# A change to a kernel

A Trainium2 kernel in raw Bass. Each change is traced through the code before it is run; then its result is given, and at the end why.

## The inputs

From the reference program:

~~~python
D_MODEL = 1024
BATCH = 1
SEQ = 256
DEPTH = 2
GRID_W = 64
CTX_LEN = 256
N_MIXERS = 3
N_MOD = 9
D_FF = 2816
MACARON_W = 0.5
NORM_EPS = 1e-6
NEG_INF = -1e9
DA_HEADS = 8
DA_HEAD_DIM = 64
DA_Q_BLOCK = 128
ROPE_BASE = 10000.0
ROPE_PAIRS = DA_HEAD_DIM // 4
NA_HEADS = 16
NA_HEAD_DIM = D_MODEL // NA_HEADS
NA_ROWS = 8
NA_COLS = 16
RW_HEAD = 64
RW_HEADS = D_MODEL // RW_HEAD
RW_DECAY_LORA = 64
RW_AAA_LORA = 64
RW_GATE_LORA = 160
RW_LN_EPS = 64e-5
RMS_EPS = 1e-6
Q_BLOCK = 128
MLA_HEADS = 4
MLA_NOPE = 64
MLA_ROPE = 32
MLA_V = 64
MLA_Q_LORA = 256
MLA_KV_LORA = 128
MLA_WIDTH = MLA_HEADS * MLA_V
ROPE_THETA = 10000.0
GDN_HEADS = 4
GDN_DK = 128
GDN_DV = 128
GDN_CONV = 4
GDN_CHUNK = 64
GDN_WIDTH = GDN_HEADS * GDN_DV
MOBA_HEADS = 4
MOBA_DH = 64
MOBA_BLOCK = 256
MOBA_TOPK = 3
MOBA_WIDTH = MOBA_HEADS * MOBA_DH
T5_BUCKETS = 32
T5_MAX_DIST = 2048
MIX_WIDTH = MLA_WIDTH + GDN_WIDTH + MOBA_WIDTH
IN_COLS = sum(IN_SIZES)
_drawn_inputs = setup_inputs
def setup_inputs(seed=0):
    out = dict(first_inputs(seed))
    for name, value in second_inputs(seed + 1).items():
        if name != "x":
            out[name + "_2"] = value
    return out
def setup_inputs(seed=0):
    import zlib
    import numpy as np
    out = dict(_drawn_inputs(seed))
    spreads = {}
    factors = {'da_subln_g': 3.15,
     'na_rpb': 5.884,
     'norm_w_2': 6.126,
     'mla_q_norm_2': 8.0,
     'mla_kv_norm_2': 8.0,
     'gdn_norm_w_2': 8.0,
     't5_table_2': 3.663,
     'final_norm_w_2': 2.808}
    for name, (base, spread) in spreads.items():
        noise = np.random.default_rng([zlib.crc32(name.encode()), seed]).standard_normal(out[name].shape)
        drawn = base * np.exp(spread * noise) if base else spread * noise
        out[name] = __import__('jax').numpy.asarray(drawn.astype(out[name].dtype))
    for name, factor in factors.items():
        out[name] = (out[name] * factor).astype(out[name].dtype)
    return out
~~~

## The kernel

This version passes the check below. Parts that the changes do not touch are left out, as marked.

~~~python
from contextlib import ExitStack, contextmanager
import numpy as np
import concourse.bass as bass
from concourse import mybir
F32 = mybir.dt.float32
F32R = mybir.dt.float32r
ALU = mybir.AluOpType
ACT = mybir.ActivationFunctionType
AX = mybir.AxisListType
P = 128
D = 1024
DC = D // P
# ... lines 13 to 15 left out
LAYERS = 2
N_MOD = 9
F = 2816
FC = F // P
# ... lines 20 to 22 left out
ADA_N = 512
ADA_HEAD = 5
# ... lines 25 to 27 left out
GRID_W = 64
# ... lines 29 to 44 left out
def _constants():
    f = np.float32
    i = np.arange(P)
    parts = {}
# ... lines 49 to 90 left out
    kc = np.arange(GRID_W)
# ... lines 92 to 106 left out
    return np.ascontiguousarray(np.concatenate(list(parts.values()), axis=1))
# ... lines 108 to 110 left out
class Tally:
    def __init__(self):
        self.n, self.term = 0, None
    def up(self, k=1):
        self.n += k
        return self.now()
    def now(self):
        return self.n if self.term is None else self.term + self.n
# ... lines 119 to 129 left out
def repeat(eng, turns, *tallies):
    with eng.Fori(0, turns) as i:
        before = [t.n for t, _ in tallies]
        for t, per in tallies:
            t.term = i * per
            if isinstance(t, Banks):
                assert per % t.count == 0
                t.turn = i * (per // t.count)
        yield i
        for (t, per), b in zip(tallies, before):
            assert t.n - b == per, (t.n - b, per)
            t.term = None
            if isinstance(t, Banks):
                t.turn = None
            t.n = b + per * turns
def build(nc, A, out, const, tab_dram, rows_dram):
    with ExitStack() as ctx:
        def sb(name, shape):
            return ctx.enter_context(nc.sbuf_tensor(name, shape, F32))
        def sem(name):
            return ctx.enter_context(nc.semaphore(name))
        banks = ctx.enter_context(nc.psum_tensor("banks", [P, 8, 512], F32))
        psum = [banks[:, b, :] for b in range(8)]
# ... lines 153 to 168 left out
        gate2 = sb("gate2", [P, 2, 2])
        lams = sb("lams", [P, 8])
        warm = sb("warm", [P, 1])
        stat = sb("stat", [P, 2, 32])
        half = sb("half", [P, 2, T])
        rootR = ctx.enter_context(nc.sbuf_tensor("rootR", [P, 2, 2 * TT], F32R))
        identR = ctx.enter_context(nc.sbuf_tensor("identR", [P, P], F32R))
        with nc.sbuf_tensor("ada_buf", [P, 768 + DC * ADA_N], F32) as ada_buf:
            pass
        brev = sb("brev", [P, 5, SEQ])
        prob = sb("prob", [P, 2, 2, T])
        probT = sb("probT", [P, 2, TT, P])
        maskb = sb("maskb", [P, 2, SEQ])
        probn = sb("probn", [P, 2, T])
        negm = sb("negm", [P, 2, 2, 2])
        rsum = sb("rsum", [P, 2, 2, 2])
        t5w = sb("t5w", [33, 5])
        galog = sb("galog", [P, LAYERS, 2, GH])
        gs = sb("gs", [P, 16, GN])
        normsum = probn[:, 1, :]
        vraw = scratch[:, 0:4 * P].rearrange("p (a n) -> p a n", a=4)
# ... lines 190 to 195 stand in the diff
        sqh = ada_buf[:, 256:256 + T]
        sqx = scratch[:, DC * T:2 * DC * T].rearrange("p (k t) -> p k t", t=T)
        sums1 = maskb[:, 0, 0:8 * TT]
# ... lines 199 to 210 left out
        vtok = big[:, 16 * T:24 * T].rearrange("p (m n) -> p m n", n=D)
        adaw = [big[:, s * DC * ADA_N:(s + 1) * DC * ADA_N] for s in range(3)]
        adaw += [scratch[:, DC * ADA_N:2 * DC * ADA_N], ada_buf[:, 768:768 + DC * ADA_N],
                 yT[:, :, :].rearrange("p a b -> p (a b)")]
        adaw = [w.rearrange("p (k n) -> p k n", k=DC) for w in adaw]
        adak = [[w[:, k, :] for k in range(DC)] for w in adaw]
        ada_cols = [A["ada_w"][l].rearrange("(k p) n -> p k n", p=P) for l in range(LAYERS)]
# ... lines 218 to 260 left out
        hprob = probn[:, :, :].rearrange("p s (h n) -> p s h n", h=2)
# ... lines 262 to 274 left out
        rawb_first = sem("rawb_first")
        rawb_in = [sem(f"rawb_in{hh}") for hh in range(2)]
        ada_in = [sem(f"ada_in{s}") for s in range(ADA_HEAD + 1)]
# ... lines 278 to 283 stand in the diff
        ada_turned = sem("ada_turned")
        ada_added = sem("ada_added")
        mla_in = sem("mla_in")
# ... lines 287 to 307 left out
        vec_step = sem("vec_step")
# ... lines 309 to 496 left out
        HALF_W = STAT_W // 2
        TAIL = (FC - F0) * P
        STAGES = ["ffn00", "da", "ffn01", "ffn10", "na", "ffn11", "hy0", "hy1"]
# ... lines 500 to 506 stand in the diff
        DA_LEAD, DA_REST = 30, 32
        NA_LEAD, NA_REST = (29, 31), (30, 33)
        def da_unit(n):
            g, i = divmod(n + 8, 8)
# ... lines 511 to 513 left out
        def da_rot(n):
            g, i = da_unit(n)
            first = 4 if g == 0 else 2
            return (0, 2, 1, 3)[i - first] if i is not None and first <= i < first + 4 else None
        def da_head(n, after):
            h, r = divmod(n - 3 - after, 4)
            return h if r == 0 and 0 <= h < 8 else None
        def da_products():
            plan, uses, full, turn = {}, [0] * 8, 0, 0
            def take(key, bank=None, counted=1):
                nonlocal full, turn
                full += counted
                if bank is None:
# ... lines 527 to 547 left out
        GA, GA_USES = da_products()
# ... lines 549 to 567 left out
        NG, NG_USES = na_products()
# ... lines 569 to 577 left out
        def chunks_of(parts):
            return [dst[:, k - k0, :] for dst, k0, k1 in parts for k in range(k0, k1)]
        SIZES = []
        for st in run:
# ... lines 582 to 591 left out
        def _(sp):
            sp.dma_start(cst[:, 0:FIRST_TABLES], const[:, 0:FIRST_TABLES]).then_inc(const_in, 16)
            def ada_piece(m):
                n, s = HEAD_PIECE[m], HEAD_SLOT[m]
                sp.dma_start(adaw[s], ada_cols[0][:, :, n * ADA_N:(n + 1) * ADA_N]).then_inc(ada_in[s], 16)
# ... lines 597 to 607 left out
            def stream(n, parts):
# ... lines 609 to 613 left out
                if nblk.n == 0:
# ... lines 615 to 618 left out
                    sp.wait_ge(ada_full, 1)
# ... lines 620 to 711 left out
        def rep(ap, m):
            return bass.AP(tensor=ap.tensor, offset=ap.offset, ap=[ap.ap[0], [0, m], ap.ap[1]])
        def column(j, t):
            a = rootR[:, j, t:t + 1]
            return bass.AP(tensor=a.tensor, offset=a.offset, ap=[a.ap[0], [0, P]])
        def wide(ap, m):
            return bass.AP(tensor=ap.tensor, offset=ap.offset, ap=[ap.ap[0], ap.ap[1], [0, m]])
# ... lines 719 to 723 left out
        ident, flip, ones, upto = c("ident"), c("flip"), c("ones"), c("upto")
        STEPS = MLA_QK ** -0.5
        @block.tensor
# ... lines 727 to 733 stand in the diff
                    n = tl["ada"].now()
                    tl["ada"].up()
                    pe.wait_ge(landed, value)
                    if not isinstance(n, int) or n:
                        pe.wait_ge(ada_rows, n)
                for k in ks:
                    for j in range(4):
                        ins = mm(o[32 * j:32 * j + 32, 0:P], sc[:, k, :], w[k][:, j * P:j * P + P],
                                 start=(k == 0), stop=(k == DC - 1))
                if ks[-1] == DC - 1:
                    ins.then_inc(ada_full, 1)
            def ada_turn(o=psum[7]):
                n = tl["adat"].now()
                tl["adat"].up()
                pe.wait_ge(ada_rows, n + 1)
# ... lines 749 to 762 stand in the diff
            def bank(pool, frees):
                b, full, free = pool.take()
                if not (isinstance(free, int) and free == 0):
                    pe.wait_ge(frees[b - pool.first], free)
                return psum[b]
            def gbank():
                return bank(gemm, gemm_free)
            def sbank():
                return bank(small, small_free)
            def stats(groups, nt):
                o = sbank()
                for g, parts in enumerate(groups):
                    for t in range(nt):
                        for k, a in enumerate(parts):
                            ins = mm(o[:, g * nt + t:g * nt + t + STAT_W], a[:, t * P:t * P + P], ones[:, 0:STAT_W],
                                     start=(k == 0), stop=(k == len(parts) - 1))
                ins.then_inc(small_full, 1)
            def spread(n, o=None, full=small_full):
                pe.wait_ge(diag_ready, tl["diag"].up())
                o = sbank() if o is None else o
# ... lines 783 to 786 left out
            def own_stats():
                o = sbank()
                for k in (4, 5, 6, 7, None):
                    if k is None:
                        pe.wait_ge(sum_ready, tl["sum"].up())
# ... lines 792 to 801 left out
            def head_together(os, u0):
# ... lines 803 to 807 left out
                for k in range(DC):
# ... lines 809 to 817 left out
                    if k == 3:
                        head_mul(3)
                        pe.wait_ge(w_half, tl["half"].up())
# ... lines 821 to 825 left out
            def first_sums():
                pe.wait_ge(sum_ready, tl["sum"].up())
# ... lines 828 to 842 left out
            def postnorm(st, c0):
                total, last8 = triple(st, 0), triple(st, DC - 1)
# ... lines 845 to 858 left out
                for b in range(3):
                    pe.wait_ge(gemm_free[b], gemm.n // gemm.count)
                pe.wait_ge(sum_ready, tl["sum"].up())
                column_sums(0, total[:, 0], all_ones).then_inc(sums_full, 1)
# ... lines 863 to 865 left out
                pe.wait_ge(gemm_free[3], gemm.n // gemm.count)
# ... lines 867 to 880 left out
            def product3(o, parts):
                for n, (a, b, wait) in enumerate(parts):
                    if wait is not None:
# ... lines 884 to 899 left out
            def by_halves():
                pe.wait_ge(w_half, tl["half"].up())
                return [x[:, 0, :].rearrange("p (k n) -> p k n", k=DC) for x in (wh, wl)], (w_lo, tl["w"].up())
            def first_weights():
                w = weights(0, DC, 256)
                pe.wait_ge(w_half, tl["half"].up())
# ... lines 906 to 910 left out
            def out_proj(src, c0, kc, ready, r0, turned):
                def blocks(first):
                    for b in range(4):
                        w = weights(b % 2, kc, P)
                        product3(gbank()[:, 0:T - c0],
                                 [(both(w, k, slice(0, P)), both(src, k, slice(c0, T)),
                                   (ready, r0 + k + 1) if first and b == 0 else None)
                                  for k in range(kc)]).then_inc(gemm_full, 1)
# ... lines 919 to 925 left out
            def da_heads():
# ... lines 927 to 930 left out
                def ga(*key):
                    slot, before, _ = GA[key]
                    if before:
                        pe.wait_ge(ga_free[slot], before)
# ... lines 935 to 940 left out
                pe.wait_ge(ada_rows, tl["ada"].n)
                pe.wait_ge(ada_added, tl["ada"].n - 1)
# ... lines 943 to 1027 left out
            def na_heads():
# ... lines 1029 to 1032 left out
                def unit_bank(m):
                    slot, before, _ = NG["unit", m]
                    if before:
                        pe.wait_ge(ga_free[slot], before)
# ... lines 1037 to 1043 left out
                pe.wait_ge(ada_rows, tl["ada"].n)
                pe.wait_ge(ada_added, tl["ada"].n - 1)
                for m in NA_STEPS:
                    g, i = da_unit(m)
                    n, j = divmod(m, 2)
                    if m == NA_TURN:
                        slot, before, _ = NG["turn", m]
                        pe.wait_ge(ga_free[slot], before)
# ... lines 1052 to 1114 left out
            def hybrid(l):
# ... lines 1116 to 1129 left out
                def four(o, pairs):
                    for h in range(GH):
                        parts = pairs(h)
# ... lines 1133 to 1139 left out
                for tok in HY_PE:
                    kind, *at_ = tok
                    if kind == "W":
# ... lines 1143 to 1145 left out
                        if b == 0:
                            late = HY_BLOCKS[1]
                            w[n] = weights(0, DC, 256)
                            if l == 0:
                                pe.wait_ge(w_half, tl["half"].up())
# ... lines 1151 to 1156 left out
                            for k in range(DC):
# ... lines 1158 to 1160 left out
                                if l and k == DC // 2 - 2:
                                    pe.wait_ge(w_half, tl["half"].up())
# ... lines 1163 to 1205 left out
                    elif kind in ("Di", "Fd"):
# ... lines 1207 to 1209 left out
                        mm(o, ones, d, start=True, stop=True).then_inc(hg_full, 1)
# ... lines 1211 to 1217 left out
                    elif kind == "Cu":
                        pe.wait_ge(gate_set, l + 1)
                        o = take(*tok)
                        mm(o[:, 0:GN], upto, gs[:, 9, :], start=True, stop=True).then_inc(hg_full, 1)
# ... lines 1222 to 1304 left out
                    elif kind == "Md":
# ... lines 1306 to 1308 left out
                        mm(o[:, 0:SEQ], ones, d[:, 0:SEQ], start=True, stop=True).then_inc(hg_full, 1)
# ... lines 1310 to 1330 left out
                    elif kind == "Mv":
# ... lines 1332 to 1335 left out
                        mm(o, ckv[:, t * P:t * P + P], wukv[:, :], start=True, stop=True).then_inc(hg_full, 1)
# ... lines 1337 to 1391 left out
                    elif kind == "O":
                        b, j = at_
                        cols = slice(j * P, j * P + P)
# ... lines 1395 to 1406 left out
                        if b == 1:
                            pe.wait_ge(*((w_lo, tl["w"].up()) if j else (w_half, tl["half"].up())))
# ... lines 1409 to 1446 left out
            for st in run:
                c0, streams = shape_of(st)
                if st.startswith("ffn"):
                    u0 = tl["u"].n
                    tl["u"].up(DC * len(streams))
                    def gates(first, carries, halves=False):
                        for s in range(2):
                            if s and (carries or first and st != run[0]):
                                ada_turn()
                            if first and s == 0:
                                os = [gbank()[:, 0:T - c0] for a in range(3)]
                                if st == run[0]:
                                    made = head_together(os, u0)
                                else:
                                    made = together(os, first_weights(), lambda k: both(u2, k, slice(c0, T)),
                                                    [u0 + len(streams) * (k + 1) for k in range(DC)])
                                for ins in made:
# ... lines 1464 to 1470 left out
                            for a in range(1 if first else 0, 2):
                                o = gbank()
                                product3(o[:, 0:T - c0],
# ... lines 1474 to 1483 stand in the diff
                            gates(False, carries, True)
                        with repeat(pe, kc // 2 - (part == 0) - (c0 > 0), (gemm, 4), (tl["w"], 2), *ada) as i:
                            gates(False, carries)
                        if st == run[0] and part == 1:
# ... lines 1488 to 1491 left out
                            mm(o[0:5, 0:TAB], t5w[:, :], c("hot")[0:33, :], start=True, stop=True).then_inc(small_full, 1)
                        g0 = tl["g"].n
                        tl["g"].up(kc)
                        out_proj(g2, c0, kc, g_ready, g0, carries and part == 1)
# ... lines 1496 to 1528 left out
        def _(act):
            gemm, small = Banks(0, 4), Banks(4, 2)
            own = Tally()
            tl = {k: Tally() for k in ("h", "var", "n", "g", "gm", "sq", "negm", "probn", "pv", "o", "vh", "aa", "head",
                                       "yadd", "w0", "w1", "split", "ada", "p")}
            def do(ins, *signals):
                ins.then_inc(act_step, 1)
                act.wait_ge(act_step, own.up())
                for s in signals:
                    act.sem_inc(s, 1)
            A_ = nc.scalar.activation
            def product(pool=None):
                pool = pool or gemm
# ... lines 1542 to 1551 stand in the diff
                    for dst, k0, k1 in fill_parts(st, j):
                        act.dma_start(dst, ada_cols[l][:, k0:k1, c * ADA_N:(c + 1) * ADA_N]).then_inc(fill_in[j], 16)
            def fill_bank(to):
                return psum[0] if to in ("da", "na") else psum[6]
            def ada_out(o=psum[6], *free):
                n = tl["ada"].now()
                tl["ada"].up()
                act.wait_ge(ada_full, n + 1)
                if not isinstance(n, int) or n:
                    act.wait_ge(ada_turned, n)
                do(A_(adarow, o[:, 0:P], ACT.Copy), ada_rows, *free)
            def squares(ks):
                for k in ks:
                    act.wait_ge(h_ready, tl["h"].up())
                    A_(sqx[:, k, :], hT[:, k, :], ACT.Square).then_inc(sq_ready, 1)
            def scaled(l, sub, k, streams, src=None, *free):
                for s in streams:
                    a = slice(s * CTX, s * CTX + SEQ)
                    e = slice((s - streams[0]) * CTX, (s - streams[0]) * CTX + SEQ)
                    do(A_(yT[:, k, a], yT[:, k, a] if src is None else src[:, e], ACT.Copy,
# ... lines 1572 to 1587 left out
            def lead(s, n=SLOT):
                act.wait_ge(gemm_full, gemm.now())
# ... lines 1590 to 1600 left out
            def lead_front(a, e, ready):
# ... lines 1602 to 1604 left out
                act.wait_ge(gemm_full, gemm.now())
# ... lines 1606 to 1610 left out
            def lead_columns():
# ... lines 1612 to 1614 left out
                act.wait_ge(gemm_full, gemm.now())
# ... lines 1616 to 1622 left out
            def da_heads():
# ... lines 1624 to 1627 left out
                for n in DA_STEPS:
# ... lines 1629 to 1664 left out
                    if n == -4:
                        l, m = divmod(tl["ada"].n, N_MOD * D // ADA_N)
                        act.dma_start(adaw[-1], ada_cols[l][:, :, m * ADA_N:(m + 1) * ADA_N]).then_inc(ada_in[-1], 16)
# ... lines 1668 to 1718 left out
            def hybrid(l):
# ... lines 1720 to 1722 left out
                act.wait_ge(v_hyb, tl["vh"].up())
# ... lines 1724 to 1901 left out
            do(A_(sc[:, :, 0], vec[:, 0, V_CC:V_CC + DC], ACT.Silu))
            do(A_(sc[:, :, 1], vec[:, 0, V_C:V_C + DC], ACT.Silu), sc_ready)
# ... lines 1904 to 1913 left out
            for st in run:
                c0, streams = shape_of(st)
                if st in SUB:
# ... lines 1917 to 1919 left out
                    else:
                        shift(l, sub, [0, 1] if st == "na" else streams)
                    if st == run[0]:
# ... lines 1923 to 1928 stand in the diff
                    for part, kc in enumerate((F0, FC - F0)):
                        carries = st in ADA_STAGES
                        ada, n0 = [(tl["ada"], 1)] if carries else [], tl["ada"].n
                        alone = [c0 > 0 and part == 0, c0 > 0]
                        def gate_pair(i, first, last):
                            for s in range(2):
                                o, _ = product()
                                act.wait_ge(g_ready, tl["g"].now())
                                tl["g"].up()
                                do(A_(half[:, s, 0:w], o[:, 0:w], ACT.Silu), silu_ready)
                                gemm.up()
# ... lines 1940 to 1944 left out
                                do(A_(gR[:, 0, 2 * i + s:2 * i + s + 1, c0:T], half[:, s:s + 1, 0:w], ACT.Copy), gh_ready)
                            if last:
                                lead_next()
                        if alone[0]:
# ... lines 1949 to 1955 stand in the diff
                                tl["g"].up()
                                do(A_(half[:, s, 0:w], o[:, 0:w], ACT.Silu), silu_ready)
                                gemm.up()
                                lead(s)
# ... lines 1960 to 1970 stand in the diff
                                o, free = product()
                                do(A_(yT[:, b:b + 1, c0:T], o[:, 0:w].rearrange(one, a=1), ACT.Copy), free)
                                if c0 and b == DC - 2:
                                    lead_halves()
                                else:
                                    lead_next()
                    for k in range(DC):
                        gemm.up()
                        if k < DC - 2:
                            lead_next()
                        if k == 2 and FILLS.get(st) == 2:
                            fill_load(st, [1])
# ... lines 1983 to 2054 left out
                                    ALU.pow).then_inc(last_root, 1)
        @block.vector
        def _(dve):
# ... lines 2058 to 2064 stand in the diff
                dve.wait_ge(vec_step, own.up())
                for s in signals:
                    dve.sem_inc(s, 1)
            def product(pool=None):
                pool = pool or gemm
                b, full, _ = pool.take()
                dve.wait_ge(gemm_full if pool is gemm else small_full, full)
                return psum[b], (gemm_free if pool is gemm else small_free)[b - pool.first]
            def ada_add(o=psum[7], *free):
                n = tl["ada"].now()
                tl["ada"].up()
                dve.wait_ge(ada_turned, n + 1)
                if isinstance(n, int) and n < ADA_HEAD:
                    n = HEAD_PIECE[n]
# ... lines 2079 to 2084 stand in the diff
            def coef_out(l, sub):
                m = mod[:, l]
                do(stt(coefG[:, 3 * l + sub], m[:, (3 * sub + 2) * DC:(3 * sub + 3) * DC, :], 1.0 if sub == 1 else 0.5,
# ... lines 2088 to 2091 left out
            def stt(out_, in0, scalar, in1, op0=ALU.mult, op1=ALU.mult):
                return V.scalar_tensor_tensor(out=out_, in0=in0, scalar=scalar, in1=in1, op0=op0, op1=op1)
            def squares_sum():
                for k in range(1, 4):
                    dve.wait_ge(sq_ready, k + 1)
                    do(V.tensor_tensor(normsum, sqx[:, 0, :] if k == 1 else normsum, sqx[:, k, :], ALU.add))
                tl["sq"].up(DC)
                dve.sem_inc(sum_ready, 1)
            def own_variance():
                o, free = product(small)
                do(V.tensor_scalar(stat[:, 0, 4:4 + TT], o.rearrange("p (t n) -> p t n", n=P)[:, :, 0], 1.0 / D, EPS,
                                   ALU.mult, ALU.add), free, var_ready)
# ... lines 2104 to 2112 left out
            def norm(to, c0, streams, k, rs):
                if to in SUB:
                    V.tensor_tensor(yT[:, k, c0:T], hT[:, k, c0:T], rs[:, 0:T - c0], ALU.mult).then_inc(n_ready, 1)
                else:
                    scale = vec[:, 0, V_NW + int(to[2]) * DC + k:V_NW + int(to[2]) * DC + k + 1]
                    stt(yT[:, k, CTX:T], hT[:, k, CTX:T], scale, rs[:, CTX - c0:T - c0]).then_inc(n_ready, 1)
            def low(to, streams, k):
                a = slice(CTX * streams[0], T)
                if k == 1 and FILLS.get(run[run.index(to) - 1]) == 2:
                    dve.wait_ge(ada_full, tl["ada"].n + 2)
# ... lines 2123 to 2125 left out
            def head_norm(to):
# ... lines 2127 to 2138 left out
                dve.sem_inc(n_ready, 4)
# ... lines 2140 to 2153 left out
                dve.sem_inc(n_ready, 4)
                for k in range(4, DC):
                    low(to, [0, 1], k)
                dve.sem_inc(free, 1)
            def first_norm(to, c0, streams, b):
# ... lines 2159 to 2167 left out
                dve.sem_inc(free, 1)
# ... lines 2169 to 2179 left out
            def rest_halves():
                b = tl["split"].n
                dve.wait_ge(n0_half, tl["half"].up())
# ... lines 2183 to 2188 left out
            def residual(st, c0, streams, chunk, to):
                l, sub = SUB[st]
                nt, old = (T - c0) // P, 4 + c0 // P
                total = triple(st, 0)
# ... lines 2193 to 2195 left out
                def summed(k):
                    dve.wait_ge(sq2_ready, tl["sq2"].up())
                    if k:
                        do(V.tensor_tensor(total[:, :, c0:T], total[:, :, c0:T], triple(st, k)[:, :, c0:T], ALU.add))
                for k in range(DC - 1):
# ... lines 2201 to 2211 left out
                    if k == DC - 2:
                        summed(k)
                        dve.sem_inc(sum_ready, 1)
                    if feed and c0 and k == DC - 2:
                        b = tl["split"].n
                    elif feed and k == DC - 3:
                        b = tl["split"].n
                        if not c0:
                            dve.wait_ge(n0_tail, tl["tail"].up())
# ... lines 2221 to 2223 left out
                elif feed:
                    dve.wait_ge(n0_half, tl["half"].up())
# ... lines 2226 to 2231 left out
                if feed and c0:
                    dve.wait_ge(n0_half, tl["half"].up())
# ... lines 2234 to 2248 left out
                else:
                    dve.wait_ge(n1_half, tl["cols"].up())
# ... lines 2251 to 2267 left out
                def scale(k):
                    if k == DC - 1:
                        dve.wait_ge(gy_ready, tl["gy"].up())
                    V.tensor_tensor(yT[:, k, c0:T], yT[:, k, c0:T], r[:, 0:T - c0], ALU.mult).then_inc(vec_step, 1)
                    scaled.append(own.up())
                def add(k):
                    dve.wait_ge(vec_step, scaled[k])
                    V.tensor_tensor(hT[:, k, c0:T], hT[:, k, c0:T], yT[:, k, c0:T], ALU.add).then_inc(vec_step, 1)
# ... lines 2276 to 2281 left out
                if feed and c0:
                    dve.wait_ge(n1_half, tl["cols"].up())
                    rest_columns(b, 0, w_half)
                rs, free2 = product(small)
                for k in range(DC):
                    dve.wait_ge(vec_step, added[k])
# ... lines 2288 to 2295 left out
                dve.sem_inc(free, 1)
                dve.sem_inc(free2, 1)
# ... lines 2298 to 2372 left out
            def na_heads():
# ... lines 2374 to 2396 left out
                for m in NA_STEPS:
# ... lines 2398 to 2431 left out
                    if m == NA_REST[0]:
                        dve.wait_ge(n0_half, tl["half"].up())
# ... lines 2434 to 2441 left out
            def hybrid(l):
# ... lines 2443 to 2448 left out
                dve.sem_inc(v_hyb, 1)
# ... lines 2450 to 2466 left out
                def statistics(o, free, means):
                    for a, e, at_, inv, eps in means:
                        do(V.tensor_scalar(stat[:, 0, a:e], o[:, at_:at_ + e - a], inv, eps, ALU.mult, ALU.add))
                    dve.sem_inc(free, 1)
                    dve.sem_inc(var_ready, 1)
                for tok in HY_DVE:
# ... lines 2473 to 2478 left out
                    elif kind == "C":
# ... lines 2480 to 2485 left out
                        dve.sem_inc(conv_done, 1)
# ... lines 2487 to 2520 left out
                    elif kind == "Cb":
# ... lines 2522 to 2529 left out
                        dve.sem_inc(decay_in, 1)
# ... lines 2531 to 2663 left out
                    elif kind == "Ss":
# ... lines 2665 to 2667 left out
                        if b == 2:
                            tl["sq"].up(2)
                            dve.sem_inc(sum_ready, 1)
                    elif kind == "Oe":
# ... lines 2672 to 2677 left out
                        if b == 3:
                            for j in range(2):
                                k = 2 * b + j
                                o, free = product(hw_full, "O", b, j)
                                do(V.tensor_tensor(hT[:, k, CTX:T], hT[:, k, CTX:T], o[:, 0:SEQ], ALU.add), free, h_ready)
                                weighted(k)
                        elif b == 0:
                            dve.wait_ge(hw_full, HP[l, "O", 0, 1][2])
                            do(V.tensor_tensor(x, x, banks[:, 0:2, 0:SEQ], ALU.add), hb_free[0], hb_free[1], h_ready, h_ready)
                        else:
                            o, free = product(hw_full, "O", b)
                            do(V.tensor_tensor(x, x, two(o), ALU.add), free, h_ready, h_ready)
                        for k in (2 * b, 2 * b + 1) if b < 3 else ():
                            weighted(k)
                        if l == LAYERS - 1:
                            dve.sem_inc(fin_in, 1)
            dve.sem_inc(g_ready, 2)
# ... lines 2695 to 2700 stand in the diff
            for k in range(DC):
                o, _ = product()
                copy = V.tensor_copy(hT[:, k, :], o[:, :])
# ... lines 2704 to 2707 left out
            for free in gemm_free:
                dve.sem_inc(free, 2)
# ... lines 2710 to 2712 left out
            for l in range(LAYERS):
                do(V.tensor_copy(mod[:, l], wide(vec[:, 1 + l, 0:N_MOD * DC], 2)))
            own_variance()
            dve.wait_ge(lam_in, 16)
            for j in range(2):
                do(V.tensor_tensor_reduce(half[:, 0, 0:64], lamv[:, 128 * j:128 * j + 64],
                                          lamv[:, 128 * j + 64:128 * j + 128], 1.0, 0.0, ALU.mult, ALU.add,
                                          lams[:, j:j + 1]))
            dve.sem_inc(lam_exp, 1)
            own_parts(0)
            for st in run:
# ... lines 2724 to 2726 left out
                    head_norm(st)
                if st.startswith("ffn"):
                    w = T - c0
# ... lines 2730 to 2736 stand in the diff
                                _, free_a = product()
                                o, free_b = product()
                                dve.wait_ge(silu_ready, tl["silu"].up())
                                do(V.tensor_tensor(half[:, s, 0:w], half[:, s, 0:w], o[:, 0:w], ALU.mult),
# ... lines 2741 to 2745 left out
                                dve.wait_ge(gh_ready, tl["gh"].up())
                                k = 2 * i + s
                                do(V.tensor_tensor(gR[:, 1, k:k + 1, c0:T], half[:, s:s + 1, 0:w],
                                                   gR[:, 0, k:k + 1, c0:T].bitcast(F32), ALU.subtract), g_ready)
                            if last:
# ... lines 2751 to 2760 stand in the diff
                                dve.wait_ge(silu_ready, tl["silu"].up())
                                do(V.tensor_tensor(half[:, s, 0:w], half[:, s, 0:w], o[:, 0:w], ALU.mult),
                                   free_a, free_b, gm_ready)
                                rest(s)
                                dve.wait_ge(gh_ready, tl["gh"].up())
                                k = bass.ds(i * 2 + s + 2 * alone[0], 1)
                                do(V.tensor_tensor(gR[:, 1, k, c0:T], half[:, s:s + 1, 0:w],
                                                   gR[:, 0, k, c0:T].bitcast(F32), ALU.subtract), g_ready)
                        if alone[1]:
                            gate_pair(kc // 2 - 1, False, True)
                        if part == 0:
                            for b in range(DC):
                                gemm.up()
                                if c0 and b == DC - 2:
                                    rest_halves()
                                else:
# ... lines 2777 to 2782 stand in the diff
                        coef_out(0, 1)
                    elif st == "ffn01":
                        for sb_ in range(2):
                            coef_in(1, sb_)
                        coef_out(1, 0)
                    elif st == "ffn10":
# ... lines 2789 to 2794 stand in the diff
                        o, free = product()
                        do(V.tensor_tensor(yT[:, k, c0:T], yT[:, k, c0:T], o[:, 0:w], ALU.add), free, y_added)
                    residual(st, c0, streams, add, to)
                elif st in ("da", "na"):
                    if st == "da":
# ... lines 2800 to 2802 left out
                        do(V.tensor_scalar(lams[:, 4:5], lams[:, 4:5], -LAM_INIT, None, ALU.add))
# ... lines 2804 to 2810 left out
                    def copied(k):
                        gemm.up()
# ... lines 2813 to 2827 left out
def kernel(**inputs):
# ... lines 2829 to 2832 left out
    for name in INS:
        a = np.ascontiguousarray(inputs[name])
        arrays[f"in_{name}"] = a
        A[name] = nc.dram_tensor(f"in_{name}", a.shape, F32, kind="ExternalInput").ap()
# ... lines 2837 to 2844 left out
~~~

## The check

Each version is built for the chip and then run in the instruction-level simulator with its race detector on. The run must end, and the outputs must be finite and agree with the reference within bounds. A version can fail by a data race, a semaphore race, a deadlock, NaN or inf, wrong values, a read of memory that it has not written, or a refusal by the build. The simulator fills memory that was never written with NaN and refuses most reads of bytes that still belong to an earlier tile. The race detector takes semaphore waits and drains, with what follows from them, as order. Queue order serves between TensorE's matmuls and transposes, except in the row-tile case below; on another engine it does not order a compute instruction's write after an earlier compute instruction's read, whatever the distance. It also counts as data races, when nothing orders them, two engines on one PSUM bank and 32-partition quadrant, reads included; two matmuls from different row tiles of one tiling mode into one bank and quadrant; and two Pool instructions in which different Q7 cores both read or both write the same 16 partitions, the cores being counted from each operand's start partition. A wait on an engine's compute instruction covers its earlier compute instructions. Most reads of SBUF or PSUM bytes last written under another tensor's name are refused, padding included.

## Change 1, to the kernel above

~~~diff
--- before.py
+++ after.py
@@ -190,6 +190,8 @@
         lamv = scratch[:, 4 * P:4 * P + 256]
         tline = probn[0:5, 0, 0:TAB]
         sc = sb("silu_c", [P, DC, 32])
+        pick = sb("pick", [P, 2, 32])
+        ada_sum = probn[:, :, :]
         adarow = gs[:, :, :].rearrange("p a n -> p (a n)")
         mods = mod[:, :, :, :].rearrange("p l c s -> p (l c) s")
         ring3 = scratch[:, 0:9 * T].rearrange("p (j a t) -> p j a t", j=3, a=3)
@@ -278,6 +280,8 @@
         w_in = [sem(f"w_in{s}") for s in range(2)]
         w_hi = sem("w_hi")
         w_lo = sem("w_lo")
+        ada_half = [sem(f"ada_half{h}") for h in range(2)]
+        ada_summed = sem("ada_summed")
         ada_full = sem("ada_full")
         fill_in = [sem(f"fill_in{j}") for j in range(2)]
         ada_rows = sem("ada_rows")
@@ -500,7 +504,7 @@
         run = STAGES
         ADA_STAGES = ("ffn00", "ffn01")
         FILLS = {"ffn00": 2, "da": 1, "ffn01": 2, "ffn10": 2, "na": 1}
-        ADA_MID_FIRST, ADA_MID = 16, 4
+        ADA_KS = (range(0, DC // 2), range(DC // 2, DC))
         DA_PIECE, DA_TURNS, NA_TURN = 4, (4, 12), 4
         DA_STEPS = range(-8, 38)
         OUT_STEP = 30
@@ -727,7 +731,7 @@
         def _(pe):
             gemm, small, opsum = Banks(0, 4), Banks(4, 2), Banks(6, 2)
             tl = {k: Tally() for k in ("u", "g", "w", "sq", "sum", "diag", "qkv", "v", "probn", "probT", "bias", "on",
-                                       "vh", "aa", "ada", "adat", "p", "sq2", "half")}
+                                       "vh", "aa", "ada", "adat", "p", "sq2", "half", "summed")}
             mm = nc.tensor.matmul
             def ada_mul(w, landed, value, o=psum[6], ks=range(DC)):
                 if ks[0] == 0:
@@ -749,14 +753,26 @@
                 if not isinstance(n, int) or n:
                     pe.wait_ge(ada_added, n)
                 nc.tensor.transpose(o[:, 0:P], adarow, ident).then_inc(ada_turned, 1)
-            def ada_next(carries):
-                if carries:
-                    n = tl["ada"].now()
-                    before = ADA_HEAD + (ADA_MID if tl["ada"].n > ADA_MID_FIRST else 0)
-                    ada_mul(adak[ADA_HEAD - 1], ada_in[ADA_HEAD - 1], n * 16 + 16 * (2 - before))
+            def ada_columns(o=psum[6]):
+                n = tl["ada"].now()
+                tl["ada"].up()
+                pe.wait_ge(ada_summed, tl["summed"].up())
+                pe.wait_ge(ada_rows, n)
+                for st_ in range(2):
+                    for j in range(4):
+                        ins = mm(o[32 * j:32 * j + 32, 0:P], pick[:, st_, :], ada_sum[:, st_, j * P:j * P + P],
+                                 start=(st_ == 0), stop=(st_ == 1))
+                ins.then_inc(ada_full, 1)
             fills = [Tally() for j in range(2)]
+            ada_landed = [0]
             def fill_mul(st, j, o, ks=range(DC)):
                 parts = fill_parts(st, j)
+                if j == 0 and st in ADA_STAGES:
+                    if ks[0] == 0:
+                        ada_landed[0] += 16 * (FC // 2 + 1)
+                        pe.wait_ge(ada_half[1], ada_landed[0])
+                    ada_mul(chunks_of(parts), ada_half[0], ada_landed[0], o, ks)
+                    return
                 if ks[0] == 0:
                     fills[j].up(16 * len(parts))
                 ada_mul(chunks_of(parts), fill_in[j], fills[j].now(), o, ks)
@@ -1474,10 +1490,11 @@
                                          [(both(w, k, slice(a * P, a * P + P)), both(u2, k, slice(c0, T)),
                                            all_in if a == 0 and k == DC // 2 else None)
                                           for k in range(DC)]).then_inc(gemm_full, 1)
-                        ada_next(carries)
+                        if carries:
+                            ada_columns()
                     for part, kc in enumerate((F0, FC - F0)):
                         carries = st in ADA_STAGES
-                        ada = [(tl["ada"], 1), (tl["adat"], 1)] if carries else []
+                        ada = [(tl["ada"], 1), (tl["adat"], 1), (tl["summed"], 1)] if carries else []
                         if part == 0:
                             gates(True, carries)
                         if c0:
@@ -1542,10 +1559,11 @@
                 b, full, _ = pool.take()
                 act.wait_ge(gemm_full if pool is gemm else small_full, full)
                 return psum[b], (gemm_free if pool is gemm else small_free)[b - pool.first]
-            def ada_load(carries, n, i):
-                if carries:
-                    l, c = divmod(n, N_MOD * D // ADA_N)
-                    act.dma_start(adaw[ADA_HEAD - 1], ada_cols[l][:, :, bass.ds(i * ADA_N + c * ADA_N, ADA_N)]).then_inc(ada_in[ADA_HEAD - 1], 16)
+            def ada_load(n, i, h):
+                l, c = divmod(n, N_MOD * D // ADA_N)
+                ks = slice(ADA_KS[h][0], ADA_KS[h][-1] + 1)
+                cols = slice(c * ADA_N, (c + 1) * ADA_N) if i is None else bass.ds(i * ADA_N + c * ADA_N, ADA_N)
+                act.dma_start(adaw[ADA_HEAD - 1][:, ks, :], ada_cols[l][:, ks, cols]).then_inc(ada_half[h], 16)
             def fill_load(st, js):
                 for j in js:
                     l, c = divmod(tl["ada"].n + j, N_MOD * D // ADA_N)
@@ -1923,6 +1941,9 @@
                         ada_out()
                     elif FILLS.get(run[run.index(st) - 1]):
                         ada_out(fill_bank(st))
+                if st in ADA_STAGES:
+                    for h in range(2):
+                        ada_load(tl["ada"].n, None, h)
                 if st.startswith("ffn"):
                     w = T - c0
                     one = "p (a n) -> p a n"
@@ -1949,7 +1970,6 @@
                             gate_pair(0, True, False)
                         with repeat(act, kc // 2 - sum(alone), (gemm, 4), (own, 6 + len(ada)), (tl["g"], 2), (tl["gm"], 2),
                                     (tl["w0"], 32), (tl["w1"], 32), (tl["split"], 2), *ada) as i:
-                            ada_load(carries, n0, i)
                             for s in range(2):
                                 o, _ = product()
                                 act.wait_ge(g_ready, tl["g"].now())
@@ -1960,11 +1980,13 @@
                                 act.wait_ge(gm_ready, tl["gm"].up())
                                 do(A_(gR[:, 0, bass.ds(i * 2 + s + 2 * alone[0], 1), c0:T], half[:, s:s + 1, 0:w], ACT.Copy),
                                    gh_ready)
+                                if carries:
+                                    ada_load(n0 + 1, i, s)
                             if carries:
                                 ada_out()
                         if alone[1]:
                             gate_pair(kc // 2 - 1, False, True)
-                        if part == 1 and FILLS.get(st):
+                        if part == 1 and FILLS.get(st) and not carries:
                             fill_load(st, [0])
                         if part == 0:
                             for b in range(DC):
@@ -2058,7 +2080,7 @@
             gemm, small = Banks(0, 4), Banks(4, 2)
             own = Tally()
             tl = {k: Tally() for k in ("root", "wide", "silu", "exp", "pv", "aa", "sq", "sq2", "copy", "gy", "split", "uh", "gh", "ada", "half", "sums",
-                                       "tail", "cols")}
+                                       "tail", "cols", "landed0", "landed1")}
             V = nc.vector
             def do(ins, *signals):
                 ins.then_inc(vec_step, 1)
@@ -2079,6 +2101,24 @@
                 m = mods[:, 4 * n:4 * n + 4, :] if isinstance(n, int) else mods[:, bass.ds(n * 4, 4), :]
                 do(V.tensor_tensor(m, m, o[:, 0:P].rearrange("p (a n) -> p a n", n=32)[:, :, 0:2], ALU.add),
                    ada_added, *free)
+            made = [0, 0]
+            def ada_partial(h):
+                if h == 0:
+                    dve.wait_ge(ada_full, tl["ada"].now() + 1)
+                dve.wait_ge(ada_half[h], tl["landed0" if h == 0 else "landed1"].up(16))
+                for k in ADA_KS[h]:
+                    for s in range(2):
+                        total, w, by = ada_sum[:, s, :], adak[ADA_HEAD - 1][k], sc[:, k, s:s + 1]
+                        if k == 0:
+                            ins = V.tensor_scalar(total, w, by, None, ALU.mult)
+                        else:
+                            dve.wait_ge(vec_step, made[s])
+                            ins = stt(total, w, by, total, ALU.mult, ALU.add)
+                        ins.then_inc(vec_step, 1)
+                        made[s] = own.up()
+                if h:
+                    dve.wait_ge(vec_step, made[1])
+                    dve.sem_inc(ada_summed, 1)
             def coef_in(l, sub, ks=slice(0, DC)):
                 m = mod[:, l, (3 * sub + 1) * DC:(3 * sub + 2) * DC, :]
                 do(stt(coefA[:, 3 * l + sub, ks], m[:, ks], 1.0, wide(v_norm(l, 2 * sub)[:, ks], 2), ALU.add, ALU.mult))
@@ -2695,6 +2735,9 @@
             do(V.memset(sc[:, :, :], 0.0), sc_zero)
             do(V.memset(lams[:, 7:8], -0.5))
             do(V.memset(gate2[:, :, 0], 1.0))
+            do(V.memset(pick[:, :, :], 0.0))
+            do(V.memset(pick[:, 0, 0:1], 1.0))
+            do(V.memset(pick[:, 1, 1:2], 1.0))
             do(V.memset(t5w[0:32, 4:5], 0.0))
             do(V.memset(t5w[32:33, :], 1.0), t5_set)
             small.up()
@@ -2730,7 +2773,8 @@
                     if st != run[0] and st not in ADA_STAGES:
                         ada_add()
                     for part, kc in enumerate((F0, FC - F0)):
-                        ada = [(tl["ada"], 1)] if st in ADA_STAGES else []
+                        carries = st in ADA_STAGES
+                        ada = [(tl["ada"], 1), (tl["landed0"], 16), (tl["landed1"], 16)] if carries else []
                         alone = [c0 > 0 and part == 0, c0 > 0]
                         def gate_pair(i, first, last):
                             for s in range(2):
@@ -2751,10 +2795,12 @@
                                 rest_next()
                         if alone[0]:
                             gate_pair(0, True, False)
-                        with repeat(dve, kc // 2 - sum(alone), (gemm, 4), (own, 6 + len(ada)), (tl["silu"], 2), (tl["gh"], 2),
+                        with repeat(dve, kc // 2 - sum(alone), (gemm, 4), (own, 6 + carries * (1 + 2 * DC)), (tl["silu"], 2), (tl["gh"], 2),
                                     (tl["split"], 2), *ada) as i:
                             for s in range(2):
-                                if s and ada:
+                                if carries:
+                                    ada_partial(s)
+                                if s and carries:
                                     ada_add()
                                 _, free_a = product()
                                 o, free_b = product()
@@ -2777,6 +2823,7 @@
                                     rest_next()
                     if st == "ffn00":
                         o, free = product(small)
+                        dve.wait_ge(ada_full, tl["ada"].n + 1)
                         do(V.tensor_copy(tline, o[0:5, 0:TAB]), free, line_ready)
                         coef_out(0, 0)
                         coef_in(0, 1)
@@ -2789,6 +2836,9 @@
                         coef_out(1, 1)
                     elif st == "ffn11":
                         coef_out(1, 2)
+                    if st in ADA_STAGES:
+                        for h in range(2):
+                            tl[f"landed{h}"].up(16)
                     def add(k):
                         if k == DC - 2 and st in ADA_STAGES:
                             ada_add()
~~~

### Trace

1. The diff, hunk by hunk.
- Tensors: `pick` [P,2,32] is new (256 bytes per partition). `ada_sum` is all of `probn`, [P,2,T].
- Semaphores `ada_half[0..1]` and `ada_summed`.
- `ADA_KS` holds chunks 0-3 and 4-7.
- PE: tally `summed`. `ada_columns` (8 matmuls into psum[6]) replaces `ada_next`. `fill_mul` j=0 in ffn00 and ffn01 waits on `ada_half`.
- ACT: `ada_load` loads half a piece into adaw[4]. The first piece is loaded before the part loop and the next inside it; the old `fill_load(st,[0])` is skipped there.
- DVE: `ada_partial`, tallies `landed0/1`, pick memsets, a wait before `tline`, a new `own` count.

2. Arithmetic. Old: row s of each 32-row block was the sum over k and p of sc·w. Now `ada_sum[p,s,:]` is the sum over k of `sc[p,k,s]*w[p,k,:]`. `pick[:,0,0:1]` and `pick[:,1,1:2]` are 1 and the rest 0, so the two matmuls put the column sums in rows 0 and 1, and rows 2-31 get zero. `start=(st_ == 0)` runs once per quadrant j before that quadrant's `stop` matmul. The Trainium skill (PSUM) gives the clear per bank and 32-partition quadrant, so quadrant 1's start does not hurt quadrant 0. The values are right.

3. Does `probn` share bytes with adaw[4]? `ada_buf` is released at once, so the next tensors may reuse it. It has 768+4096=4864 floats. With T=512 and TT=4, brev 1280, prob 2048, probT 1024 and maskb 512 add up to 4864. If allocation is consecutive, probn starts just past the end, so the new sums do not overwrite the weights they read.

4. Piece numbers. The old wait `n*16 + 16*(2-before)` at n=5 gives 32, and PE comes to the first `ada_columns` of ffn00 with five products done. Gates run FC//2=11 times: pieces 5..15. Fills are 16 and 17, the da pieces 18 and 19, ffn01 makes 20..30, fills 31 and 32. The later 33, 34 and 35 close at 36=2·18.
ACT before the loop loads `tl["ada"].n`=5. Trip i loads n0+1+i, so trip 0 loads 6 and the last of part 1 loads 16. In ffn01 the range is 20..31, c=2..13 in layer 1. No load crosses layer boundary 18.

5. Landing counts. Each `ada_half[h]` gets 12 increments of 16 in ffn00 = 192. DVE uses 16, 32, ..., 176 in eleven trips, then adds 16 at the stage end: 192. ffn01 starts at 208, the thirteenth load. PE waits 16·12=192 on both halves for the fill, and 384 in ffn01. All agree. Can two DMAs on one semaphore overlap? The next load of half s is issued after `act.wait_ge(gm_ready, ...)` of s. DVE signals that only after `ada_partial(s)` had waited for the previous load of the half. One load is in flight per semaphore, so no intermediate count can mislead.

6. Overwrite of adaw[4]. Trip i, half 0: DVE reads chunks 0-3, then its gate multiply goes through `do`, which waits for the whole `vec_step` count before `gm_ready`. The reads are complete before ACT's DMA. Half 1 is the same with s=1. The first ffn00 load follows five `ada_out` waits, hence `ada_full`≥5 and all head products. In ffn01, the load stands just ahead of the old trip 0 load, and `ada_out(fill_bank(st))` precedes both; no ACT instruction lies between the two places.

7. Overwrite of `ada_sum`. DVE has added four pieces on entering ffn00. `dve.wait_ge(ada_full, tl["ada"].now() + 1)` is 5 in trip 0, 6 in trip 1, 10 in trip 5, 15 in trip 10. Trip i sums piece 5+i, and count 5+i means piece 4+i's columns are complete. PE no longer reads the old sums. After the loops the tally is 15 and the `tline` wait asks 16, which covers piece 15. Head use as `normsum` is closed by `own_variance`, whose `product(small)` waits for PE's statistics. In ffn01 the count is 19, wait 20, behind the da fill product and da's residual.

8. DVE chaining. k=0 writes total without reading it. Every later stt waits `made[s]`, the completion of the previous write and read of that same slice. The Trainium skill says the DRAIN does not protect a same-engine read after write; here each such step has a semaphore wait. `ada_partial(1)` begins at k=4 and waits a value made earlier in the same trip. At the end `made[1]` is the latest instruction, which covers s=0 too, and then `ada_summed` rises.
Scalar `sc[:, k, s:s+1]`: written by ACT. Has DVE any order on it? The wait for `ada_full`≥5 follows PE products that read sc, so it closes through PE. Operands are fp32 SBUF at partition 0, all 512 columns; the scalar is [P,1], legal for VectorE.

9. Step count per DVE trip: six old, one `ada_add`, 2·8 partial = 23. `6 + carries * (1 + 2 * DC)` = 23. `landed0` and `landed1` rise 16 each. PE raises ada, adat and summed by 1 each. ACT's `own` stays 6+1, since DMAs do not use `do`. The assertions in `repeat` hold.

10. Could the three engines wait in a ring? Trip 0: PE issues s=0 products, `ada_turn` (needs ada_rows 5, already done), s=1 products, then waits `ada_summed` 1. DVE makes both partials from piece 5, with the s=0 gate and `ada_add` around them, and needs only work PE issued before its wait. ACT's `ada_out` needs ada_full 6, after ada_columns. In trip 1 PE's s=0 and s=1 banks are freed by trip 0's DVE gates, and its turn needs ada_rows 6 from ACT's trip 0 end. DVE's partial(0) needs ada_full 6 and landed 32, loaded in ACT's trip 0. Nothing waits forward. In the last trip the extra load is piece 16, whose storage DVE has released.

11. psum[6]: `pe.wait_ge(ada_rows, n)` with n=5 means ACT has copied product 4. Thus no bank conflict with ACT. psum[7] keeps its old guards.

12. Fill j=0: PE reads `chunks_of(fill_parts(st, 0))`, but the data now goes to adaw[4] alone. The lines of `fill_parts` are left out. If some chunk of it lay elsewhere, for instance because `sums1` takes the start of maskb, which step 3 puts under chunk 7, that chunk would not be loaded. The printed lines do not show that it does. `fill_in[0]` and `fills[0]` both skip the two stages, so later fills still count alike. `low` waits `tl["ada"].n + 2` = 18, which products 16 and 17 still give.

13. `pick` is memset through `do` three times, each waited, and DVE's first `ada_summed` comes after them. PE's first read is ordered. The pick writes add to `own` outside any loop.

14. Weighing. Counts, overwrite orders and the ring check all close. The riskiest new access is DVE's k=0 write over `ada_sum` while PE may be reading it, and `dve.wait_ge(ada_full, tl["ada"].now() + 1)` closes it. What remains is the storage of fill 0 and any unseen alias of `probn`. The forecast is that the version passes.

Verdict before the run: it passes the check (chance of passing: 77 in 100).

### Result

The version passed the check. It also gave the right result on a Trainium2 chip.

## Why change 1 passed

A near version failed with a data race:

~~~text
RaceCondition: Single-core race (core 0)
READ(ada_buf) without proper synchronization with prior op WRITE(ada_buf) that updates ada_half0 to 208, but this READ only waited on ada_half0 >= 192. The prior op is SDMA packets on HWDGE queue of Activation (qActDynamicHW) engines 0,1,2,3,4,5,6,7,8,9,10,11,12,13,14,15 (#46 on engine 0).
Prior Instruction I-12775 : ACT DMACopy out=[dt.float32@ada_buf_set+768:[[4864, 128], [512, 4], [1, 512]]] in=[dt.float32@in_ada_w_set+9438208:[[9216, 128], [1179648, 4], [1, 512]]] queue=qActDynamicHW mode=Copy oob_is_err=True cce_op=AluOpType.bypass single_packet=False ant_dge_precooked=True  update:S[ada_half0]+=16
[cut]
~~~

From that version to this one:

~~~diff
--- before.py
+++ after.py
@@ -1987,4 +1987,6 @@
                         if alone[1]:
                             gate_pair(kc // 2 - 1, False, True)
+                        if part == 1 and FILLS.get(st) and not carries:
+                            fill_load(st, [0])
                         if part == 0:
                             for b in range(DC):
@@ -2835,4 +2837,7 @@
                     elif st == "ffn11":
                         coef_out(1, 2)
+                    if st in ADA_STAGES:
+                        for h in range(2):
+                            tl[f"landed{h}"].up(16)
                     def add(k):
                         if k == DC - 2 and st in ADA_STAGES:
~~~

It could most easily break where the landing counts cross from ffn00 to ffn01.

ACT issues twelve loads per half in ffn00: one before the parts and eleven in the trips. `ada_half[0]` therefore ends at 192. DVE uses eleven of them, up to 176. The twelfth is fill piece 16, which PE reads after waiting for 192.

`tl[f"landed{h}"].up(16)` counts that load for DVE, so its first ffn01 wait is 192+16 = 208.

The near version lacks this line, so its first ffn01 wait is 176+16 = 192, already met by the old load. The message shows it: the read "only waited on ada_half0 >= 192", while the write brings `ada_half0` to 208. The source offset 9438208 is 1024·9216+1024, layer 1 column 1024, which is piece 20, the first of ffn01.

The other hunk between the two versions restores `fill_load(st, [0])` for stages that are not in `ADA_STAGES`, such as ffn10. It does not act in ffn00 or ffn01, so it does not touch the wait that the message reports.

The rule comes from the message and from the Trainium skill's DMA page: data has landed only at that load's full count. The near version's effect on a chip was not run.

Within a stage, `act.wait_ge(gm_ready, ...)` holds each reload until DVE has finished that half. `dve.wait_ge(ada_full, tl["ada"].now() + 1)` protects `ada_sum` from PE's earlier reads.

The trace in hindsight. The forecast was right. Step 5 decided it: 192 landed, 176 used by DVE, 16 added at the stage end, and 208 in ffn01, exactly the pair of counts in the message. Step 12 left open the storage of fill 0, since `fill_parts` is left out. The pass settles that the chunks PE reads there hold loaded data, and the chip run agrees. Step 3's placement of `probn` rested on "If allocation is consecutive". Step 6's cover for the first loads rested partly on left-out ACT lines.

To carry over. When one semaphore's loads are consumed by two engines, check that each engine's running count also includes the loads that the other consumes, above all at the first wait of the next stage.
